# A change to a kernel

A Trainium2 kernel in Tile. Each change is traced through the code before it is run; then its result is given, and at the end why.

## The inputs

From the reference program:

~~~python
D_MODEL = 2048
BATCH = 1
SEQ = 256
DEPTH = 1
CHUNK = 64
Q_BLOCK = 128
PLE_DIM = 256
NORM_EPS = 1e-6
RW_HEADS = 16
RW_HEAD_DIM = 64
RW_WIDTH = RW_HEADS * RW_HEAD_DIM
RW_DECAY_LORA = 64
RW_A_LORA = 64
RW_GATE_LORA = 160
RW_GN_EPS = 64e-5
RW_COLS = 3 * RW_WIDTH + RW_DECAY_LORA + RW_A_LORA + RW_GATE_LORA
RW_SPLITS = (RW_WIDTH, 2 * RW_WIDTH, 3 * RW_WIDTH, 3 * RW_WIDTH + RW_DECAY_LORA, 3 * RW_WIDTH + RW_DECAY_LORA + RW_A_LORA)
MLA_HEADS = 8
MLA_Q_RANK = 512
MLA_KV_RANK = 512
MLA_NOPE = 128
MLA_ROPE = 64
MLA_V = 128
MLA_COLS = MLA_Q_RANK + MLA_KV_RANK + MLA_ROPE
ROPE_BASE = 10000.0
GATE_COLS = 2 * D_MODEL
IN_COLS = RW_COLS + MLA_COLS + GATE_COLS
D_FF = 5632
CONV_W = 3
kernel_name = 'hybrid_rwkv7_mla_convffn_block'
~~~

The reference program's inputs, by name, type and shape:

~~~text
x: float32 [1, 256, 2048]
p: float32 [1, 1, 256, 256]
positions: int32 [1, 256]
pre_mix_norm: float32 [1, 2048]
w_in: float32 [1, 2048, 8544]
rw_mu: float32 [1, 3360]
rw_w0: float32 [1, 1024]
rw_w2: float32 [1, 64, 1024]
rw_a0: float32 [1, 1024]
rw_a2: float32 [1, 64, 1024]
rw_g2: float32 [1, 160, 1024]
rw_k_k: float32 [1, 1024]
rw_k_a: float32 [1, 1024]
rw_r_k: float32 [1, 16, 64]
rw_lnx_w: float32 [1, 1024]
rw_lnx_b: float32 [1, 1024]
mla_q_norm: float32 [1, 512]
mla_w_q_up: float32 [1, 512, 1536]
mla_kv_norm: float32 [1, 512]
mla_w_kv_up: float32 [1, 512, 2048]
w_branch_rw: float32 [1, 1024, 2048]
w_branch_mla: float32 [1, 1024, 2048]
w_out: float32 [1, 2048, 2048]
post_mix_norm: float32 [1, 2048]
pre_ffn_norm: float32 [1, 2048]
w_up: float32 [1, 2048, 11264]
conv_w: float32 [1, 3, 11264]
conv_b: float32 [1, 11264]
w_down: float32 [1, 5632, 2048]
post_ffn_norm: float32 [1, 2048]
w_ple: float32 [1, 256, 2048]
w_ple_gate: float32 [1, 2048, 2048]
ple_norm: float32 [1, 2048]
~~~

## The kernel

This version passes the check below. Parts that the changes do not touch are left out, as marked.

~~~python
from contextlib import ExitStack, nullcontext
from itertools import chain
import numpy as np
import concourse.bass as bass
import concourse.tile as tile
from concourse import mybir
F32 = mybir.dt.float32
F32R = mybir.dt.float32r
I32 = mybir.dt.int32
AF = mybir.ActivationFunctionType
ALU = mybir.AluOpType
AX = mybir.AxisListType
PSUM = bass.MemoryType.PSUM
P = 128
T = 256
D = 2048
KB = D // P
C = 64
NCH = T // C
NPAIR = 8
NFF = 44
WC = 1024
NH = 8
DS = float(np.exp(-0.5))
STEP, CHUNK, SUB = 2.4, 2.8, 1.56
NONE, READY, FREE, HOLD, AHEAD, TAIL = 0, 2, 3, 5, 6, 7
INV_FREQ = [1.0, 0.7498942017555237, 0.5623413324356079, 0.4216965138912201, 0.3162277638912201, 0.23713737726211548,
# ... lines 28 to 33 left out
_VEC = [("g_pre", 16), ("g_ffn", 16), ("mu", 27), ("w0", 8), ("a0", 8), ("k_k", 8), ("k_a", 8), ("r_k", 8),
# ... lines 35 to 39 left out
NV = _n
_CST = [("ident", 128), ("bones", 128), ("gmask", 128), ("lm", 32), ("m16", 4), ("m32", 2), ("i16", 16),
        ("smask", 256), ("hsel", 2)]
_CSM = [("ones", 2), ("amask", 384), ("freq", 1)]
# ... lines 44 to 51 left out
NM = _n
def _consts():
    c, mc = np.zeros((128, NC_), np.float32), np.zeros((128, NM), np.float32)
    def put(k, a):
        d, o = (c, CO) if k in CO else (mc, MO)
        d[:, o[k]:o[k] + a.shape[1]] = a
    i = np.arange(128)
    put("ident", np.eye(128))
    blk = (i[:, None] // 64 == i[None, :] // 64)
    put("bones", blk * 1.0)
# ... lines 62 to 75 left out
    put("freq", np.tile(np.array(INV_FREQ, np.float32), 4)[:, None])
    return c, mc
_TWO_PI = 2.0 * np.pi
def _bits(v, n):
    m, e = np.frexp(v)
    return float(np.ldexp(np.floor(m * 2 ** n), e - n))
# ... lines 82 to 85 left out
MAGIC = 12582912.0
PIMAX = 3.1415925
def hybrid_block(tc, A):
    nc = tc.nc
    es = ExitStack()
    mm = nc.tensor.matmul
    act = nc.scalar.activation
    tt = nc.vector.tensor_tensor
    ts = nc.vector.tensor_scalar
    stt = nc.vector.scalar_tensor_tensor
    cp = es.enter_context(tc.tile_pool(name="cp", bufs=1))
    cst = cp.tile([P, NC_], F32, name="cst")
    vec = cp.tile([P, NV], F32, name="vec")
    def V(k, i=0, n=1):
        return vec[:, VO[k] + i:VO[k] + i + n]
    def K(k, i=0, n=128):
        return cst[:, CO[k] + i:CO[k] + i + n]
    st = cp.tile([P, 64], F32, name="st")
    sp = es.enter_context(tc.tile_pool(name="sp", bufs=4))
    wp = es.enter_context(tc.tile_pool(name="wp", bufs=2))
    nch = [0]
    def wchunk(ap, k, keep=None):
        nch[0] += 1
        h, l = [], []
        with tc.high_priority(None if nch[0] > 8 else 0):
            raw = wp.tile([P, WC], F32, name="raw", bufs=3)
            nc.sync.dma_start(raw[:], ap)
            for c in range(0, WC, 512):
                if keep is None:
                    hi = wp.tile([P, 512], F32R, name="hi", bufs=5)
                    lo = wp.tile([P, 512], F32R, name="lo", bufs=5)
                else:
                    hi, lo = keep(c // 512)
                nc.scalar.copy(hi[:], raw[:, c:c + 512])
                tt(out=lo[:], in0=raw[:, c:c + 512], in1=hi[:].bitcast(F32), op=ALU.subtract)
                h.append(hi)
                l.append(lo)
        def cols(s):
            def at(i, c, n):
                c += i * (WC // k)
                return s[c // 512][:, c % 512:c % 512 + n]
            return at
        return cols(h), cols(l)
    def split(hi, lo, src):
        act(hi, src, AF.Copy)
        tt(out=lo, in0=src, in1=hi.bitcast(F32), op=ALU.subtract)
    def fm(ps, parts, cols, first, last):
        for x, (hi, lo, mov) in enumerate(parts):
            for i in range(len(mov)):
                for c, col in enumerate(cols):
                    mm(ps[:, c, :], hi(i, col, P), mov[i][2], start=first and x == 0 and i == 0, stop=False)
        for x, (hi, lo, mov) in enumerate(parts):
            for i in range(len(mov)):
                for c, col in enumerate(cols):
                    mm(ps[:, c, 0:T], lo(i, col, P), mov[i][0], start=False,
                       stop=last and x == len(parts) - 1 and i == len(mov) - 1)
    def fm3(ps, hi, lo, cols, mov, first, last):
        n, m = len(mov), len(cols)
        for i in range(n):
            for c, col in enumerate(cols):
                f, l = first and c == 0 and i == 0, last and c == m - 1 and i == n - 1
                mm(ps[:, c, :], hi(i, col, P), mov[i][:, 0:T], start=f, stop=False)
                mm(ps[:, c, :], hi(i, col, P), mov[i][:, T:2 * T], start=False, stop=False)
                mm(ps[:, c, :], lo(i, col, P), mov[i][:, 0:T], start=False, stop=l)
            yield 1
    def tm(ps, hi, lo, sta, first, last, tok=(0, 1), halves=False):
        n = len(sta)
        for i in range(n):
            f, l = first and i == 0, last and i == n - 1
            for t in tok:
                h, x = sta[i][:, t * P:t * P + P], sta[i][:, T + t * P:T + t * P + P]
                n_ = 256 if halves and t == 1 else 512
                for g, b in enumerate(ps[t]):
                    if b is not None:
                        mm(b[:, 0:n_], h, hi(i, g * n_, n_), start=f, stop=False)
                for g, b in enumerate(ps[t]):
                    if b is not None:
                        mm(b[:, 0:n_], h, lo(i, g * n_, n_), start=False, stop=False)
                for g, b in enumerate(ps[t]):
                    if b is not None:
                        mm(b[:, 0:n_], x, hi(i, g * n_, n_), start=False, stop=l)
    RA, RB = 1.681914091, 0.703952253
    def rsqrt(dst, v, w):
        t, p = w
        ts(out=dst.bitcast(I32), in0=v.bitcast(I32), scalar1=-0.5, scalar2=float(0x5F1FFFF9), op0=ALU.mult, op1=ALU.add)
        if dst.shape[1] == 1:
            ts(out=t, in0=dst, scalar1=dst, scalar2=v, op0=ALU.mult, op1=ALU.mult)
        else:
            tt(out=t, in0=dst, in1=dst, op=ALU.mult)
            tt(out=t, in0=t, in1=v, op=ALU.mult)
        stt(out=dst, in0=t, scalar=-RA / RB, in1=dst, op0=ALU.add, op1=ALU.mult)
        if dst.shape[1] == 1:
            ts(out=t, in0=dst, scalar1=dst, scalar2=v, op0=ALU.mult, op1=ALU.mult)
        else:
            tt(out=t, in0=dst, in1=dst, op=ALU.mult)
            tt(out=t, in0=t, in1=v, op=ALU.mult)
        ts(out=p, in0=t, scalar1=-0.375 * RB ** 5, scalar2=1.25 * RB ** 3, op0=ALU.mult, op1=ALU.add)
        tt(out=p, in0=p, in1=t, op=ALU.mult)
        stt(out=dst, in0=p, scalar=-1.875 * RB, in1=dst, op0=ALU.add, op1=ALU.mult)
    def rstd_col(dst, ss, n):
        v = sp.tile([P, 6], F32, name="rv")
        w = dst.shape[1]
        ts(out=v[:, 0:w], in0=ss, scalar1=1.0 / n, scalar2=1e-6, op0=ALU.mult, op1=ALU.add)
        rsqrt(dst, v[:, 0:w], (v[:, 2:2 + w], v[:, 4:4 + w]))
    def to_fm(ptile, dst, rows, gain, kbs):
        for k in range(kbs[0], kbs[1], 2):
            ps = ptile("tr")
            for kb in (k, k + 1):
                o = ps[:, (kb - k) * T:(kb - k) * T + T]
                for t in range(2):
                    nc.tensor.transpose(o[:, t * P:t * P + P], rows[:, t, kb * P:kb * P + P], ident)
                if gain is not None:
                    g = V(gain, kb)
                    a = act(dst[kb][0], o, AF.Copy, scale=g)
                    v = stt(out=dst[kb][1], in0=o, scalar=g, in1=dst[kb][0].bitcast(F32),
                            op0=ALU.mult, op1=ALU.subtract)
            if gain is None:
                o = ps[:].rearrange("p (k t) -> p k t", k=2)
                hi, lo = (two(dst[k][x], dst[k + 1][x]) for x in range(2))
                a = act(hi, o, AF.Copy)
                v = tt(out=lo, in0=o, in1=hi.bitcast(F32), op=ALU.subtract)
        return a, v
    ident = K("ident")
    esp = ExitStack()
    big = es.enter_context(tc.tile_pool(name="big", bufs=1))
    def act_tile(nm, o=0):
        t = big.tile([P, KB * 2 * T + 128], F32R, name=nm, tag="act")
        return [(t[:, x:x + T], t[:, x + T:x + 2 * T], t[:, x:x + 2 * T]) for x in range(o, o + KB * 2 * T, 2 * T)]
    def two(a, b):
        return bass.AP(a.tensor, a.offset, [a.ap[0], [b.offset - a.offset, 2], a.ap[1]])
    def row_tile(nm, s, shape=None, dt=F32):
        return big.tile(shape or [P, 2, D], dt, name=nm, tag=f"row{s}")
    def y_tile(nm):
        return row_tile(nm, 1, [P, 16 * T + 128], F32R)[:, 8:8 + 16 * T].rearrange("p (b t) -> p b t", b=8)
    uT = act_tile("uT", 8)
    psd = esp.enter_context(tc.tile_pool(name="psd", bufs=4, space=PSUM))
    pss = esp.enter_context(tc.tile_pool(name="pss", bufs=2, space=PSUM))
    nsm = [0]
    def small(nm, par=None):
        if par is None:
            par = nsm[0] % 2
            nsm[0] += 1
        return pss.tile([P, 512], F32, name=nm, tag=f"s{par}")
    xT = row_tile("xT", 0, [P, KB, T])
    def x_load(eng, kb, n):
        eng.dma_start(xT[:, kb:kb + n, :], A["xT"][kb // 4].rearrange("p (k t) -> p k t", k=4)[:, kb % 4:kb % 4 + n, :])
    def x_split(kb):
        g = V("g_pre", kb)
        act(uT[kb][0], xT[:, kb, :], AF.Copy, scale=g)
        stt(out=uT[kb][1], in0=xT[:, kb, :], scalar=g, in1=uT[kb][0].bitcast(F32),
            op0=ALU.mult, op1=ALU.subtract)
    def x_part(q):
        x_load(nc.sync, 4 * q, 4)
        for kb in range(4 * q, 4 * q + 4):
            x_split(kb)
    xn = row_tile("xn", 1)
    xr = A["x"].rearrange("(t p) d -> p t d", p=P)
    def stat_part(i):
        t, c = i // 2, slice(i % 2 * 1024, i % 2 * 1024 + 1024)
        x = xn[:, t, c]
        nc.sync.dma_start(x, xr[:, t, c])
        act(x, x, AF.Square, accum_out=st[:, i:i + 1])
    umov = [b[2] for b in uT]
    es_z = ExitStack()
    zp = es_z.enter_context(tc.tile_pool(name="zp", bufs=2, side="right"))
    es_e = ExitStack()
    mp = es_e.enter_context(tc.tile_pool(name="mp", bufs=1))
    mp.tile([P, 8], F32, name="off")
    def e1(nm, shape=None, dt=F32):
        return mp.tile(shape or [P, T], dt, name=nm, tag="e1", bufs=5)
    def e2(nm, shape=None, dt=F32):
        return mp.tile(shape or [P, 2 * T], dt, name=nm, tag="e2", bufs=17)
    def dense(mov, chunks, kc, ahead=None, cols=(0, P)):
        ps = psd.tile([P, 2, T], F32, name="d")
        n = len(chunks)
        for q, ap in enumerate(chunks):
            if ahead is not None:
                ahead(q)
            hi, lo = early.pop() if early else wchunk(ap, kc)
            yield from fm3(ps, hi, lo, cols, mov[kc * q:kc * q + kc], q == 0, q == n - 1)
        return ps
    def win_duo(i, ahead=None):
        return dense(umov, [A["w_in"][i, q] for q in range(4)], 4, ahead)
    def run(g):
        while True:
            try:
                next(g)
            except StopIteration as e:
                return e.value
    def weave(chains, work, units):
        due = 0.0
        while chains:
            chains = [g for g in chains if next(g, None) is not None]
            due += units
            while due >= 1.0:
                due -= 1.0
                next(work, None)
    def evac(out, ps, **k):
        with tc.high_priority():
            act(out, ps, AF.Copy, **k)
    def rw_mix(ps, i, dst, nb=2):
        with tc.high_priority():
            for c in range(nb):
                act(dst[:, c, :], ps[:, c, :], AF.Copy, scale=omu[:, i + c:i + c + 1])
                stt(out=dst[:, c, 1:T], in0=ps[:, c, 0:T - 1], scalar=V("mu", i + c), in1=dst[:, c, 1:T],
                    op0=ALU.mult, op1=ALU.add)
    def scaled(out, ps, nb=2):
        evac(out, ps)
        tt(out=out, in0=out, in1=rsb[:].unsqueeze(1).to_broadcast([P, nb, T]), op=ALU.mult)
    def bcast(col, dst):
        rb = e1("rb", [P, 2, P])
        for t in range(2):
            act(rb[:, t, :], col[:, t:t + 1].to_broadcast([P, P]), AF.Copy)
        rs = small("rs")
        for t in range(2):
            nc.tensor.transpose(rs[:, t * P:t * P + P], rb[:, t, :], ident)
        if dst is None:
            return rs[:, 0:T]
        act(dst, rs[:, 0:T], AF.Copy)
# ... lines 305 to 317 left out
    def latent_norm(z, pq, gain):
        s2 = sp.tile([P, 2], F32, name="s2")
        ss = sp.tile([P, 2], F32, name="ss")
        nc.vector.tensor_copy(ss[:], pq[:, 0:4].rearrange("p (t n) -> p t n", t=2)[:, :, 0])
        tt(out=ss[:], in0=ss[:], in1=st[:, 8:10], op=ALU.mult)
        rstd_col(s2[:], ss[:], 512)
        tt(out=s2[:], in0=s2[:], in1=st[:, 6:8], op=ALU.mult)
        rs = bcast(s2, None)
        out = []
        for b in range(4):
# ... lines 328 to 330 left out
            split(o[:, 0:T], o[:, T:2 * T], n[:])
            out.append(o[:])
        return out
    warm = e2("warm")
    nc.vector.memset(warm[:, 0:P], 0.0)
    pw = small("warm")
    for _ in range(9):
        mm(pw[:, 0:P], warm[:, 0:P], warm[:, 0:P], start=True, stop=True)
    raw = wp.tile([P, WC], F32, name="raw", bufs=3)
    x_load(nc.sync, 0, 1)
    nc.scalar.dma_start(vec[:, 0:KB], A["vec"][:, 0:KB])
    nc.sync.dma_start(raw[:, 0:512], A["w_in"][1, 0][:, 0:512])
    x_load(nc.scalar, 1, 1)
    nc.sync.dma_start(raw[:, 512:WC], A["w_in"][1, 0][:, 512:WC])
    x_load(nc.scalar, 2, 1)
    x_load(nc.scalar, 3, 1)
    nc.vector.memset(st[:, 60:61], 1.0)
    act(st[:, 61:62], st[:, 60:61], AF.Copy)
    h, l = [], []
    for c in range(2):
        x_split(c)
        hi = wp.tile([P, 512], F32R, name="hi", bufs=5)
        lo = wp.tile([P, 512], F32R, name="lo", bufs=5)
        split(hi[:], lo[:], raw[:, 512 * c:512 * c + 512])
        h.append(hi)
        l.append(lo)
    for kb in (2, 3):
        x_split(kb)
    early = [[lambda i, c, n, s=s: s[(c + 256 * i) // 512][:, (c + 256 * i) % 512:(c + 256 * i) % 512 + n] for s in (h, l)]]
    cm = mp.tile([P, NM], F32, name="cm")
    def KM(k, n=128, i=0):
        return cm[:, MO[k] + i:MO[k] + i + n]
    def first(q):
        if q:
            x_part(q)
    pos_i = e1("pos_i", dt=I32)
    def second(q):
        if q == 0:
            nc.sync.dma_start(cst[:, 0:P], A["cst"][:, 0:P])
        elif q == 1:
            nc.sync.dma_start(pos_i[:], A["positions"].partition_broadcast(P))
        elif q == 3:
            stat_part(0)
    def third(q):
        if q == 0:
            nc.sync.dma_start(cm[:], A["cm"])
        elif q % 2:
            stat_part(1 + q // 2)
    def fourth(q):
        if q == 0:
            nc.sync.dma_start(vec[:, KB:], A["vec"][:, KB:])
        elif q == 1:
            stat_part(3)
        elif q == 2:
            nc.sync.dma_start(cst[:, P:NC_], A["cst"][:, P:NC_])
    def by_turns(gens, n):
        out = {}
        while len(out) < len(gens):
            for g in gens:
                for _ in range(n):
                    if g not in out:
                        try:
                            next(g)
                        except StopIteration as e:
                            out[g] = e.value
        return [out[g] for g in gens]
# ... lines 397 to 400 left out
    cosT = mp.tile([P, T], F32, name="cosT")
    sinT = mp.tile([P, T], F32, name="sinT")
    ang = e1("ang")
    nc.vector.tensor_copy(ang[:], pos_i[:])
    ts(out=ang[:], in0=ang[:], scalar1=KM("freq", 1), scalar2=None, op0=ALU.mult)
    def reduce_by(dst, src, period, shift):
        nt = e1("nt")
        ts(out=nt[:], in0=src, scalar1=1.0 / (_TWO_PI * period), scalar2=shift, op0=ALU.mult, op1=ALU.add)
        ts(out=nt[:], in0=nt[:], scalar1=MAGIC, scalar2=None, op0=ALU.add)
        ts(out=nt[:], in0=nt[:], scalar1=MAGIC, scalar2=None, op0=ALU.subtract)
        for i, c in enumerate((PI1, PI2, PI3, PI4)):
            stt(out=dst, in0=nt[:], scalar=-c * period, in1=src if i == 0 else dst, op0=ALU.mult, op1=ALU.add)
# ... lines 413 to 415 left out
    ts(out=red[:], in0=red[:], scalar1=PIMAX, scalar2=-PIMAX, op0=ALU.min, op1=ALU.max)
# ... lines 417 to 419 left out
    ts(out=red2[:], in0=red2[:], scalar1=float(np.pi / 2), scalar2=None, op0=ALU.add)
    ts(out=red2[:], in0=red2[:], scalar1=PIMAX, scalar2=-PIMAX, op0=ALU.min, op1=ALU.max)
    act(cosT[:], red2[:], AF.Sin)
    hw0 = cp.tile([P, 8], F32, name="hw0")
    ha0 = cp.tile([P, 8], F32, name="ha0")
    oka = cp.tile([P, 8], F32, name="oka")
    ts(out=hw0[:], in0=V("w0", 0, 8), scalar1=0.5, scalar2=None, op0=ALU.mult)
    ts(out=ha0[:], in0=V("a0", 0, 8), scalar1=0.5, scalar2=None, op0=ALU.mult)
    ts(out=oka[:], in0=V("k_a", 0, 8), scalar1=-1.0, scalar2=1.0, op0=ALU.mult, op1=ALU.add)
    omu = cp.tile([P, 27], F32, name="omu")
    ts(out=omu[:], in0=V("mu", 0, 27), scalar1=-1.0, scalar2=1.0, op0=ALU.mult, op1=ALU.add)
# ... lines 431 to 435 left out
    LM = zp.tile([P, 7, T], F32R, name="LM", bufs=1)
    akv = latent(lat[2:4])
    ps = run(dense(umov, [A["w_in1"][q] for q in range(2)], 8, cols=(0,)))
    rsb = mp.tile([P, T], F32, name="rsb")
# ... lines 440 to 452 left out
    zz = [[zp.tile([P, 2, T], F32, name="z0")], [], [], []]
# ... lines 454 to 457 left out
    ts(out=lora[:, 1, :], in0=lora[:, 1, :], scalar1=0.5, scalar2=0.5, op0=ALU.mult, op1=ALU.add)
    ts(out=lora[0:32, 2, :], in0=lora[0:32, 2, :], scalar1=0.5, scalar2=0.5, op0=ALU.mult, op1=ALU.add)
# ... lines 460 to 468 left out
    Q = [slice(32 * i, 32 * i + 32) for i in range(4)]
    for i in (0, 2):
        ts(out=sinT[Q[i]], in0=sinT[Q[i]], scalar1=-1.0, scalar2=None, op0=ALU.mult)
    kpe = [mp.tile([P, T], F32, name=f"kpe{i}") for i in range(2)]
# ... lines 473 to 482 left out
    def up2(ap, lat):
        ps = yield from dense(lat, [ap], 4)
        o = e2("upo", [P, 2, T])
        evac(o[:], ps[:])
        return o
    def u_part(q):
        for kb in range(4 * q, 4 * q + 4):
            stt(out=xT[:, kb, :], in0=xT[:, kb, :], scalar=V("g_pre", kb), in1=rsb[:], op0=ALU.mult, op1=ALU.mult)
        for kb in range(4 * q, 4 * q + 4, 2):
            split(*(two(uT[kb][x], uT[kb + 1][x]) for x in range(2)), xT[:, kb:kb + 2, :])
    qp = []
    for j in range(2):
# ... lines 495 to 499 left out
        a = mp.tile([P, 2, T], F32, name=f"qp{j}")
# ... lines 501 to 505 left out
    for g in range(2):
        pv = [[psd.tile([P, 512], F32, name=f"dv{t}", tag="d")] for t in range(2)]
# ... lines 508 to 514 left out
    SC = float(192.0 ** -0.5)
    mix = row_tile("mix", 0, [P, KB, T])
    ymla = y_tile("ymla")
    def attention(h, q, k):
        pr = []
        for qi in range(2):
# ... lines 521 to 527 left out
            m = mp.tile([P, 4], F32, name="m", bufs=4)
# ... lines 529 to 544 left out
        po = small("po")
# ... lines 546 to 550 left out
    def rw_in(q, zz, blocks=range(3)):
        for b in blocks:
            ps = yield from win_duo(5 + 3 * q + b)
            z = zp.tile([P, 2, T], F32, name=f"z{b}")
            rw_mix(ps, 3 + 8 * b + 2 * q, z[:])
            zz.append(z)
    rw0 = chain(rw_in(0, zz[0], (1, 2)), rw_in(1, zz[1], (0,)))
    qk = []
    def qk_up(g):
        q = yield from up2(A["w_q"][g], cq)
        k = yield from up2(A["w_kv"][g], ckv)
        qk.append((q, k))
    run(qk_up(0))
    for g in range(4):
        def work(g=g):
            if g < 3:
                yield from qk_up(g + 1)
            for _ in range(12):
                next(rw0, None)
                yield 1
# ... lines 571 to 575 left out
    def branch_mla(j):
        pb = yield from dense(ym, [A["w_bm"][j, q] for q in range(2)], 4)
        evac(mix[:, 2 * j:2 * j + 2, :], pb[:], scale=0.5)
# ... lines 579 to 581 left out
    ep = es_e.enter_context(tc.tile_pool(name="ep", bufs=1))
    Xbs, krs = [[ep.tile([P, NCH, 2, C], F32, name=f"{nm}{i}") for i in range(2)] for nm in ("Xb", "kb")]
    for n in Xbs + krs:
        nc.gpsimd.memset(n[:], 0.0)
    rp16 = ep.tile([P, 16, 2 * NCH * 16], F32, name="rp16")
    nc.gpsimd.memset(rp16[:, 15, :], 1.0)
    def bc(ap, n):
        return ap.unsqueeze(1).to_broadcast([P, n, P])
    def rw_pair(J, j, k, r, v):
        par = j % 2
        def e1(nm, shape=None, dt=F32):
            return ep.tile(shape or [P, T], dt, name=nm, tag=f"e1{par}", bufs=7)
        def e2(nm, shape=None, dt=F32):
            return ep.tile(shape or [P, 2 * T], dt, name=nm, tag=f"e2{par}", bufs=3)
        def small(nm):
            return pss.tile([P, 512], F32, name=nm, tag=f"s{par}")
        c4 = lambda ap: ap.rearrange("p (c n) -> p c n", c=NCH)
        heads = ((0, slice(0, 64)), (1, slice(64, 128)))
        lwr = ep.tile([P, 4, P], F32, name="lwr", tag="lwr", bufs=2)
        nc.scalar.dma_start(lwr[:], A["w_lora"][j].rearrange("p (a n) -> p a n", a=4))
        yield NONE, STEP
        lws = ep.tile([P, 2, P], F32R, name="lws", tag="lws", bufs=2)
# ... lines 604 to 623 left out
        pp = ep.tile([P, NCH, C + 1], F32, name=f"pp{par}", bufs=2)
# ... lines 625 to 639 left out
        if par == 0:
            J["nv"] = sp.tile([P, 4, 2, 4], F32, name="nv")
        nv = J["nv"]
        ts(out=nv[:, 0, par, :], in0=pq[:, 0:4], scalar1=1e-24, scalar2=None, op0=ALU.max)
# ... lines 644 to 657 left out
        bk = ep.tile([P, NCH, 3 * C], F32, name=f"bk{par}", bufs=1)
        kr = ep.tile([P, NCH, P], F32, name=f"kr{par}", bufs=1)
# ... lines 660 to 681 left out
        gm = ep.tile([P, NCH, 2, 2, C], F32, name=f"gm{par}", bufs=1)
        n = ep.tile([P, NCH, C], F32, name=f"n{par}", bufs=1)
        kb, Xb = krs[par], Xbs[par]
# ... lines 685 to 706 left out
        if par == 0:
            J["dg"] = ep.tile([P, 2, NCH, 16], F32, name="dg", tag="dg", bufs=1)
            J["xc"] = ep.tile([P, 2, NCH, 16], F32, name="xc", bufs=1)
# ... lines 710 to 724 left out
        for t in range(1, 16):
            if par == 1:
                pd = ep.tile([P, 2 * NCH, 16], F32, name="pd", tag="dg", bufs=1)
# ... lines 728 to 731 left out
        lgs = ep.tile([P, 3, P], F32R, name="lgs", bufs=2)
# ... lines 733 to 736 left out
        Xc = ep.tile([P, NCH, 32], F32, name=f"Xc{par}", bufs=1)
# ... lines 738 to 741 left out
        Q = [slice(32 * i, 32 * i + 32) for i in range(4)]
        def each(nm, tiles, lhsT, rhs):
            ps = small(nm)
            for c in range(NCH):
                for i, o in tiles:
                    mm(ps[Q[o], 32 * c:32 * c + 32], lhsT(i, c), rhs[Q[i], c, :], start=True, stop=True)
            return ps[:, 0:P].rearrange("p (c n) -> p c n", c=NCH)
        YH = e1("YH")
        Y, H = [YH[:, P * i:P * i + P].rearrange("p (c n) -> p c n", c=NCH) for i in range(2)]
# ... lines 751 to 756 left out
        yield NONE, STEP
        px = each("px", own, lambda i, c: H[Q[i], c, :], Xc)
        with tc.high_priority():
            tt(out=Xc[:], in0=Xc[:], in1=px, op=ALU.subtract)
            nc.vector.transpose(out=Y, in_=Xc[:])
        for i in range(4):
            nc.gpsimd.tensor_copy(Xb[Q[i], :, i // 2, i % 2 * 32:i % 2 * 32 + 32], Xc[Q[i]])
        yield NONE, STEP
        ph = each("ph", [(0, 1), (2, 3)], lambda i, c: n[Q[i], c, 32:64], Y)
        with tc.high_priority():
            act(H[Q[1]], ph[Q[1]], AF.Copy)
            nc.vector.tensor_copy(H[Q[3]], ph[Q[3]])
        yield NONE, STEP
        px = each("px", [(1, 0), (3, 2)], lambda i, c: H[Q[i], c, :], Xc)
        act(Xb[Q[0], :, 0, 32:64], px[Q[0]], AF.Copy, scale=-1.0)
        ts(out=Xb[Q[2], :, 1, 32:64], in0=px[Q[2]], scalar1=-1.0, scalar2=None, op0=ALU.mult)
        yield NONE, STEP
        bt = e2("bt", [P, NCH, 2, C])
        for h in range(2):
            hs = slice(64 * h, 64 * h + 64)
            pb = small("pb")
            for c in range(NCH):
                nc.tensor.transpose(pb[:, c * C:c * C + C], bk[hs, c, h * C:h * C + 2 * C], ident[hs, hs])
            o = pb[:, 0:T].rearrange("p (c n) -> p c n", c=NCH)
            act(bt[:, :, h, :], o, AF.Copy) if h == 0 else nc.vector.tensor_copy(bt[:, :, h, :], o)
        yield FREE, STEP
        sv = e2("sv", [P, NCH, 2, C])
        av = e2("av", [P, NCH, 2, C])
        pv = small("pv")
        two = lambda ap: ap.rearrange("p h n -> p (h n)")
        for c in range(NCH):
            nc.tensor.transpose(pv[:, c * P:c * P + P], two(vw[:, c]), ident)
        with tc.high_priority():
            act(sv[:].rearrange("p c h n -> p (c h n)"), pv[:], AF.Copy)
        nc.gpsimd.tensor_copy(av[:], sv[:])
        R = ep.tile([P, C], F32, name=f"R{par}", bufs=1)
        lo_, hi_ = slice(0, 64), slice(64, 128)
        yield NONE, STEP
        for c in range(NCH):
            yield NONE, CHUNK
            pc = small("pc")
            b = lambda i: pc[:, i * P:i * P + P]
            o = lambda i, h, hs: pc[hs, i * P + h * C:i * P + h * C + C]
            mm(b(0), two(gm[:, c, 0]), two(sv[:, c]), start=True, stop=True)
            act(R[lo_, :], o(0, 0, lo_), AF.Copy)
            act(R[hi_, :], o(0, 1, hi_), AF.Copy)
            yield NONE, CHUNK
            mm(pc[:, P:P + C], two(Xb[:, c]), R[:], start=True, stop=True)
            act(av[lo_, c, 0, :], o(1, 0, lo_), AF.Copy, scale=-1.0)
            act(av[hi_, c, 1, :], o(1, 0, hi_), AF.Copy, scale=-1.0)
            if c < NCH - 1:
                pC = pp[:, c, C:C + 1]
                s0 = ep.tile([P, 2, C], F32, name=f"s0{par}", bufs=1)
                act(two(s0[:]), two(sv[:, c]), AF.Copy, scale=pC)
            yield NONE, CHUNK
            if c < NCH - 1:
                mm(b(2), two(bt[:, c]), two(av[:, c]), start=True, stop=True)
                for h, hs in heads:
                    stt(out=sv[hs, c + 1, h, :], in0=o(2, h, hs), scalar=pC[hs], in1=s0[hs, h, :],
                        op0=ALU.mult, op1=ALU.add)
        y = e1("y", [P, NCH, C])
        py = small("yc")
        for c in range(NCH):
            for lt, rt in ((kb[:, c], sv), (gm[:, c, 1], av))[c == 0:]:
                for h, hs in heads:
                    mm(py[hs, c * C:c * C + C], lt[:, h, :], rt[:, c, h, :], start=rt is sv or c == 0, stop=rt is av)
        act(y[:], cc(py), AF.Copy)
        yield TAIL, STEP
        if par == 0:
            J["gs"] = sp.tile([P, 5, 2, NCH], F32, name="gs")
        gs = J["gs"][:, :, par]
        bc4 = lambda ap: ap.unsqueeze(2).to_broadcast([P, NCH, C])
        nc.vector.tensor_reduce(out=gs[:, 0, :], in_=y[:], axis=AX.X, op=ALU.add)
        ts(out=gs[:, 0, :], in0=gs[:, 0, :], scalar1=1.0 / C, scalar2=None, op0=ALU.mult)
        tt(out=y[:], in0=y[:], in1=bc4(gs[:, 0, :]), op=ALU.subtract)
        yield NONE, STEP
        sq = e1("sq1", [P, NCH, C])
        act(sq[:], y[:], AF.Square)
        nc.vector.tensor_reduce(out=gs[:, 1, :], in_=sq[:], axis=AX.X, op=ALU.add)
        ts(out=gs[:, 1, :], in0=gs[:, 1, :], scalar1=1.0 / C, scalar2=64e-5, op0=ALU.mult, op1=ALU.add)
        yield NONE, STEP
        if par == 1:
# ... lines 839 to 846 left out
        for c in range(NCH):
            for hs in (lo_, hi_):
                mm(pm[hs, c * C:c * C + C], y[hs, c, :], ident[hs, hs], start=c == 0, stop=c == NCH - 1)
        y = e1("yf")
        act(y[:], pm[:, 0:T], AF.Identity, scale=V("lnx_w", j), bias=V("lnx_b", j))
# ... lines 852 to 854 left out
        pg = small("pgt")
        mm(pg[:, 0:T], lgs[:, 0, :], LM[:, 3, :], start=True, stop=False)
        mm(pg[:, 0:T], lgs[:, 0, :], LM[:, 4, :], start=False, stop=False)
        mm(pg[:, 0:T], lgs[:, 2, :], LM[:, 3, :], start=False, stop=False)
        mm(pg[:, 0:T], lgs[0:96, 1, :], LM[0:96, 5, :], start=False, stop=True)
        tt(out=y[:], in0=y[:], in1=pg[:, 0:T], op=ALU.mult)
        split(yrw[:, j, 0:T], yrw[:, j, T:2 * T], y[:])
    def gate(i, tag="zt"):
        g = zp.tile([P, 2, T], F32, name="g", tag=tag)
        ps = yield from win_duo(i)
        with tc.high_priority():
            act(g[:], ps[:], AF.Tanh, scale=0.5)
        return g
    def gate_mla(j):
        g = yield from gate(25 + j)
        m = mix[:, 2 * j:2 * j + 2, :]
        stt(out=m, in0=g[:], scalar=1.0, in1=m, op0=ALU.add, op1=ALU.mult)
    grw = []
    TAGS = ["z0", "z1", "z2"] * 2 + ["zt"] * 2
    def dense_work():
# ... lines 875 to 885 left out
        for j in range(8):
            g = yield from gate(17 + j, TAGS[j])
            act(g[:], g[:], AF.Copy, scale=0.5, bias=0.5)
            grw.append(g)
    work = dense_work()
    def duo(q):
        while len(zz[q]) < 3:
            next(work)
        J = {}
        return [rw_pair(J, 2 * q + c, *[z[:, c, :] for z in zz[q]]) for c in range(2)]
    due = 0.0
    cur, nxt, old, mark, free, q = duo(0), [], [], 0, False, 0
    while cur or old:
        if old:
            m = [next(g, None) for g in old][0]
            if m is None:
                old = []
        if cur:
            m = [next(g, None) for g in cur][0]
            if m[0] == AHEAD and q < 3:
                q += 1
                nxt, mark = duo(q), 0
            free = free or m[0] == FREE
            if m[0] == TAIL:
                assert not old
                old, cur = cur, []
        if nxt and mark != READY and (mark != HOLD or free):
            mark = [next(g, None) for g in nxt][0][0]
        if nxt and mark == READY and not cur:
            cur, nxt, free = nxt, [], False
        due += m[1] if m else STEP
        while due >= 1.0:
            due -= 1.0
# ... lines 919 to 922 left out
    pe = es_t.enter_context(tc.tile_pool(name="pe", bufs=1))
    e = pe.tile([P, 2, D], F32, name="e")
    pS = pe.tile([P, 2, 2 * T], F32R, name="pS")
# ... lines 926 to 929 left out
    gtp = es_m.enter_context(tc.tile_pool(name="gtp", bufs=2))
    mixs = es_m.enter_context(tc.tile_pool(name="mxp", bufs=1)).tile([P, KB, 2 * T], F32R, name="mixs")
    yr = [yrw[:, b, :] for b in range(8)]
    for j in range(8):
        g = grw[j]
        pb = run(dense(yr, [A["w_br"][j, q] for q in range(2)], 4))
        d = slice(2 * j, 2 * j + 2)
        t3 = gtp.tile([P, 2, T], F32, name="g3")
        with tc.high_priority():
            tt(out=t3[:], in0=g[:], in1=pb[:], op=ALU.mult)
        (tt if j >= 6 else nc.gpsimd.tensor_tensor)(out=t3[:], in0=t3[:], in1=mix[:, d, :], op=ALU.add)
        def mixed(t3=t3, d=d):
            split(mixs[:, d, 0:T], mixs[:, d, T:2 * T], t3[:])
        if j < 7:
            mixed()
    es_z.close()
    esp.close()
    SIDE0 = [lambda: None] * 6
    def queued(ins):
        return nullcontext() if ins is None else tc.issue_after(ins.ins)
    def tm_all(pool, w, stat, done, late=0, keep=None, side=(), after=None):
        side = list(side)
        n = w.shape[0] // 2
        q = 0
        for gs, kc in (((0, 1), 1), ((2,), 2), ((3,), 2)):
            ps = [[pool.tile([P, 512], F32, name=f"e{t}" if g == 2 else f"o{t}{g % 3}") for g in gs] for t in range(2)]
            held = []
            if gs == (3,) and late:
                ps[1].append(pool.tile([P, 512], F32, name="o11"))
            for k in range(0, n, kc):
                own = gs == (3,) and k >= n - late
                if side:
                    side.pop(0)()
                with queued(after[q] if after and q < 2 else None):
                    hi, lo = wchunk(w[q], kc, (lambda c, k=k: keep(k - n + late + c)) if own and keep else None)
                q += 1
                a = (ps, hi, lo, [stat(k + c) for c in range(kc)], k == 0, k + kc == n)
                tm(*a, (0,) if own else (0, 1), gs == (3,) and late)
                if own:
                    held.append(a)
            for t in range(2):
                if t == 1 and held:
                    for c in range(2):
                        for p_, *r in held:
                            tm([None, [b if i == c else None for i, b in enumerate(p_[1])]], *r, (1,), True)
                        done(1, 3, ps[1][c], 256 * c)
                    continue
                for g, b in zip(gs, ps[t]):
                    done(t, g, b)
    def load(dst, src):
        return lambda: nc.sync.dma_start(dst, src)
    def gain_bc(pool, ap, name="gbc"):
        g = pool.tile([P, D], F32, name=name)
        return g, [load(g[:, c:c + 1024], ap[c:c + 1024].partition_broadcast(P)) for c in range(0, D, 1024)]
    def col4(c0):
        return st[:, c0:c0 + 8].rearrange("p (t g) -> p t g", t=2)
    def post(gb, mg, gbc, c0):
        late = []
        def done(t, g, b):
            junk = gb.tile([P, 512], F32, name="junk", bufs=2)
            cs_ = slice(g * 512, g * 512 + 512)
            with tc.high_priority():
                act(junk[:], b[:], AF.Square, accum_out=col4(c0)[:, t, g:g + 1])
                def gained():
                    tt(out=mg[:, t, cs_], in0=b[:], in1=gbc[:, cs_], op=ALU.mult)
                if g < 3:
                    gained()
                else:
                    late.append(gained)
                if len(late) == 2:
                    rstd4(st[:, c0 + 8:c0 + 10], c0)
                    for q in late:
                        q()
        return done
    def rstd4(r, c0):
        nc.vector.tensor_reduce(out=r, in_=col4(c0), axis=AX.X, op=ALU.add)
        rstd_col(r, r, D)
    def post_rows(h, mg, c0, dst, gain):
        r = st[:, c0 + 8:c0 + 10]
        for g in range(4):
            cs_ = slice(g * 512, g * 512 + 512)
            for t in range(2):
                i = stt(out=h[:, t, cs_], in0=mg[:, t, cs_], scalar=r[:, t:t + 1], in1=h[:, t, cs_], op0=ALU.mult, op1=ALU.add)
                if g == 0:
                    rows = i
            a, v = to_fm(lambda nm: trp.tile([P, 512], F32, name=nm), dst, h, gain, (4 * g, 4 * g + 4))
            if g == 0:
                order = [rows, v]
        return order + [a]
    trp = es_t.enter_context(tc.tile_pool(name="trp", bufs=2, space=PSUM))
    def embed(pool, gs):
        for g in gs:
            hi, lo = wchunk(A["w_ple"][g], 2)
            ps = [[pool.tile([P, 512], F32, name=f"e{t}")] for t in range(2)]
            tm(ps, hi, lo, [pS[:, 0, :], pS[:, 1, :]], True, True)
            for t in range(2):
                act(e[:, t, g * 512:g * 512 + 512], ps[t][0][:], AF.Copy, scale=0.5)
# ... lines 1027 to 1031 left out
    with tc.tile_pool(name="gb", bufs=1) as gb, tc.tile_pool(name="pso", bufs=1, space=PSUM, reuse_waits="tile") as pso:
        gbc, gl = gain_bc(gb, A["g_pm"])
        for t in range(2):
            pso.tile([P, 512], F32, name=f"e{t}")
        tm_all(pso, A["w_out"], lambda kb: mixs[:, kb, :], post(gb, mg, gbc, 8), side=SIDE0[:1] + [mixed] + SIDE0[2:] + gl + late_x)
        rows = post_rows(h, mg, 8, u2, "g_ffn")
        embed(pso, (0, 1))
    es_m.close()
    es_f = ExitStack()
    fp = es_f.enter_context(tc.tile_pool(name="fp", bufs=1))
    f = fp.tile([P, NFF, T], F32, name="f")
    es_g = ExitStack()
    es_g.enter_context(tc.tile_pool(name="pad", bufs=1, side="right")).tile([P, 72], F32, name="pad")
    fsp = es_g.enter_context(tc.tile_pool(name="fs", bufs=4, side="right"))
    gb = es_g.enter_context(tc.tile_pool(name="gb2", bufs=1, side="right"))
    with tc.tile_pool(name="fw", bufs=2) as fw, tc.tile_pool(name="psu", bufs=3, space=PSUM, reuse_waits="tile") as psu:
        u2m = u2
        zc = [fp.tile([P, 2, T + 2], F32, name=f"zc{i}") for i in range(2)]
        for z in zc:
            nc.gpsimd.memset(z[:, :, 0:2], 0.0)
        def conv_sum(j, ps):
            z = zc[j % 2]
            y = fw.tile([P, 2, T], F32, name="cy")
            with tc.high_priority():
                act(y[:], ps[:, :, 0:T], AF.Copy)
                tt(out=z[:, :, 2:T + 2], in0=ps[:, :, T:2 * T], in1=y[:], op=ALU.add)
        def conv(j):
            z = zc[j % 2]
            y = fw.tile([P, 2, T], F32, name="cy")
            tt(out=z[:, :, 2:T + 2], in0=z[:, :, 2:T + 2], in1=u2s[:].unsqueeze(1).to_broadcast([P, 2, T]), op=ALU.mult)
            for c in range(2):
                m = j + NFF * c
                act(y[:, c, :], z[:, c, 2:T + 2], AF.Identity, bias=V("cb", m), scale=V("cw2", m))
                stt(out=y[:, c, :], in0=z[:, c, 1:T + 1], scalar=V("cw1", m), in1=y[:, c, :], op0=ALU.mult, op1=ALU.add)
                stt(out=y[:, c, :], in0=z[:, c, 0:T], scalar=V("cw0", m), in1=y[:, c, :], op0=ALU.mult, op1=ALU.add)
            act(y[:, 0, :], y[:, 0, :], AF.Gelu_apprx_tanh)
            tt(out=f[:, j, :], in0=y[:, 0, :], in1=y[:, 1, :], op=ALU.mult)
        highs = row_tile("highs", 1, [P, 16 * T + 128], F32R)[:, 8:8 + 16 * T].rearrange("p (b n) -> p b n", b=8)
        pu, parts = {}, []
        for n, (j, q) in enumerate([(j, q) for q in range(4) for j in range(3)] + [(j, q) for j in range(3, NFF) for q in range(4)]):
            if q == 0:
                pu[j] = psu.tile([P, 2, 512], F32, name="d")
            ps = pu[j]
            with queued(rows[n] if n < 2 else None):
                keep = None if j < 3 else lambda c: (highs[:, 2 * q + c, :],
                                                     wp.tile([P, 512], F32R, name=("hi", "lo")[c], bufs=5))
                parts.append((*wchunk(A["w_up"][j, q], 4, keep), u2m[4 * q:4 * q + 4]))
            if j < 3 or q == 3:
                fm(ps, parts, [0, P], j > 2 or q == 0, q == 3)
                parts = []
            if j < 2 and q == 3:
                conv_sum(j, ps)
            if (j, q) == (0, 3):
                with queued(rows[2]):
                    for t in range(2):
                        for g in range(4):
                            junk = gb.tile([P, 512], F32, name="junk", bufs=2)
                            act(junk[:], h[:, t, g * 512:g * 512 + 512], AF.Square, accum_out=col4(18)[:, t, g:g + 1])
                r = st[:, 26:28]
                rstd4(r, 18)
            if (j, q) == (3, 0):
                rbr = fp.tile([P, 2, P], F32, name="rbr")
                for t in range(2):
                    act(rbr[:, t, :], r[:, t:t + 1].to_broadcast([P, P]), AF.Copy)
                prb = trp.tile([P, 512], F32, name="tr")
                for t in range(2):
                    nc.tensor.transpose(prb[:, t * P:t * P + P], rbr[:, t, :], ident)
                u2s = fp.tile([P, T], F32, name="u2s")
                act(u2s[:], prb[:, 0:T], AF.Copy)
# ... lines 1101 to 1106 left out
                conv(j)
    mg = row_tile("mg2", 1)
    h2 = act_tile("h2T")
    with tc.tile_pool(name="psw", bufs=1, space=PSUM, reuse_waits="tile") as psw:
        gbc, gl = gain_bc(gb, A["g_pf"])
        gple, gl2 = gain_bc(gb, A["g_pl"], "gple")
        def f_split(kb):
            s = fsp.tile([P, 2 * T], F32R, name="fsplit")
            split(s[:, 0:T], s[:, T:2 * T], f[:, kb, :])
            return s
        tm_all(psw, A["w_down"], f_split, post(gb, mg, gbc, 28), side=SIDE0 + gl + gl2)
        rows = post_rows(h, mg, 28, h2, None)
        embed(psw, (2, 3))
        orow = A["out"].rearrange("(t p) d -> p t d", p=P)
        def gated(t, g, b, c=None):
            end = c is not None
            cs_ = slice(g * 512 + (c or 0), g * 512 + (c + 256 if end else 512))
            n = 256 if end else 512
            x, b = e[:, t, cs_], b[:, 0:n]
            if g == 3 and t == 0:
                tt(out=eg[:], in0=e[:, 1, cs_], in1=gple[:, cs_], op=ALU.mult)
            th = gb.tile([P, 512], F32, name="th", tag="junk", bufs=2)
            junk = gb.tile([P, 512], F32, name="junk", bufs=2)
            with tc.high_priority():
                act(th[:, 0:n], b, AF.Tanh, scale=0.5)
                stt(out=x, in0=th[:, 0:n], scalar=1.0, in1=x, op0=ALU.add, op1=ALU.mult)
                if c == 256:
                    act(junk[:, 0:n], x, AF.Square, scale=float(D ** -0.5), accum_out=st[:, 48:49])
                else:
                    act(junk[:, 0:n], x, AF.Square, accum_out=col4(38)[:, t, g:g + 1])
                if end:
                    y = eg[:, c:c + 256]
                    stt(out=y, in0=th[:, 0:n], scalar=1.0, in1=y, op0=ALU.add, op1=ALU.mult)
                else:
                    tt(out=x, in0=x, in1=gple[:, cs_], op=ALU.mult)
                if g == 3 and t == 0:
                    finish(0)
                elif c == 0:
                    nc.vector.tensor_reduce(out=st[:, 49:50], in_=col4(38)[:, 1, :], axis=AX.X, op=ALU.add)
                    ts(out=st[:, 49:50], in0=st[:, 49:50], scalar1=1.0 / D, scalar2=1e-6, op0=ALU.mult, op1=ALU.add)
                elif c == 256:
                    last_rows()
        def out_rows(t, a, r, q):
            o, x = h[:, t, a:a + 512], eg[:] if t == 1 and a == D - 512 else e[:, t, a:a + 512]
            stt(out=o, in0=x, scalar=r, in1=o, op0=ALU.mult, op1=ALU.add)
            q.dma_start(orow[:, t, a:a + 512], o)
        def finish(t):
            r = st[:, 46 + t:47 + t]
            nc.vector.tensor_reduce(out=r, in_=col4(38)[:, t, :], axis=AX.X, op=ALU.add)
            rstd_col(r, r, D)
            for a in range(0, D, 512):
                out_rows(t, a, r, nc.scalar if a % 1024 else nc.sync)
        def last_rows():
            r, po = st[:, 47:48], [psw.tile([P, 512], F32, name=nm) for nm in ("o01", "e0")]
            for i in range(2):
                mm(po[i][:, 0:256], ident, h[:, 1, 256 * i:256 * i + 256], start=True, stop=False)
            nc.gpsimd.tensor_tensor(out=st[:, 48:49], in0=st[:, 48:49], in1=st[:, 49:50], op=ALU.add)
            nc.gpsimd.tensor_tensor(out=r, in0=st[:, 48:49], in1=mhalf[:], op=ALU.pow)
            act(rd[:], ident, AF.Copy, scale=r)
            for i in range(2):
                a = slice(256 * i, 256 * i + 256)
                mm(po[i][:, 0:256], rd[:], e[:, 1, a], start=False, stop=True)
                act(h[:, 1, a], po[i][:, 0:256], AF.Copy)
            nc.scalar.dma_start(orow[:, 1, 0:512], h[:, 1, 0:512])
            for a in (512, 1024, 1536):
                out_rows(1, a, r, nc.sync)
        es_f.close()
        es_f = ExitStack()
        lp = es_f.enter_context(tc.tile_pool(name="late", bufs=1, reuse_waits="tile"))
        late = lp.tile([P, 10, 2, 512], F32R, name="late")
        eg = lp.tile([P, 512], F32, name="eg")
        rd = lp.tile([P, P], F32, name="rd")
        mhalf = lp.tile([P, 1], F32, name="mhalf")
        nc.gpsimd.memset(mhalf[:], -0.5)
        tm_all(psw, A["w_pg"], lambda kb: h2[kb][2], gated, 10, lambda i: (late[:, i, 0, :], late[:, i, 1, :]),
               after=rows)
    es_f.close()
    es_g.close()
    es_t.close()
    es.close()
def _layout(I):
    A = {}
    f = lambda k: np.asarray(I[k])[0]
    A["xT"] = np.ascontiguousarray(np.asarray(I["x"])[0].reshape(T, 4, 4, P).transpose(1, 3, 2, 0).reshape(4, P, 4 * T))
    A["x"] = np.ascontiguousarray(np.asarray(I["x"])[0])
    A["pT"] = np.ascontiguousarray(f("p")[0].T)
    A["positions"] = np.ascontiguousarray(np.asarray(I["positions"])[0].astype(np.int32, copy=False))
    A["cst"], A["cm"] = _consts()
    i = np.arange(P)
    vec = np.zeros((P, NV), np.float32)
    def cols(k, a):
        a = np.asarray(a).reshape(-1, P).T
        vec[:, VO[k]:VO[k] + a.shape[1]] = a
# ... lines 1200 to 1212 left out
    def stat(w, blocks, kc):
        kb = w.shape[0] // P
        out = np.empty((len(blocks), kb // kc, P, kc, 2, P), np.float32)
        wr = w.reshape(kb // kc, kc, P, w.shape[1])
        for i, b in enumerate(blocks):
            for c in range(2):
                out[i, :, :, :, c, :] = wr[:, :, :, b[c]:b[c] + P].transpose(0, 2, 1, 3)
        return out.reshape(len(blocks), kb // kc, P, kc * 2 * P)
# ... lines 1221 to 1223 left out
    for q in range(4):
        for b in (1024, 0, 2048):
            blocks.append((b + 256 * q, b + 256 * q + P))
    blocks += [(o + 1088 + 256 * i, o + 1088 + 256 * i + P) for i in range(16)]
    A["w_in"] = stat(w, blocks, 4)
# ... lines 1229 to 1234 left out
    for j in range(8):
        c = slice(j * P, j * P + P)
        wl[j, :, 0], wl[j, :, 1] = np.tile(w2[:, c], (2, 1)), np.tile(a2[:, c], (2, 1))
        wl[j, :, 2], wl[j, 0:96, 3] = g2[0:128, c], np.tile(g2[128:160, c], (3, 1))
# ... lines 1239 to 1250 left out
    def mov(w):
        r = w.reshape(-1, P, D)
        q = w.reshape(-1, 2, P, D)
        return np.concatenate([r[:, :, 0:1024]] + [q[:, :, :, c:c + 512].transpose(0, 2, 1, 3).reshape(-1, P, 1024)
                                                  for c in (1024, 1536)], 0)
    A["w_out"], A["w_down"], A["w_pg"] = mov(f("w_out")), mov(f("w_down")), mov(f("w_ple_gate"))
    A["w_up"] = stat(f("w_up"), [(P * j, 5632 + P * j) for j in range(NFF)], 4)
    A["w_ple"] = np.ascontiguousarray(f("w_ple").reshape(2, P, 4, 512).transpose(2, 1, 0, 3).reshape(4, P, 1024))
    A["g_pm"], A["g_pf"], A["g_pl"] = f("post_mix_norm"), f("post_ffn_norm"), f("ple_norm")
    return {k: np.ascontiguousarray(v) for k, v in A.items()}
def kernel(**inputs):
    import concourse.bacc as bacc
    from concourse.bass_utils import run_bass_kernel_spmd
    arrays = _layout(inputs)
    nc = bacc.Bacc("TRN2", target_bir_lowering=False, num_devices=1)
    A = {k: nc.dram_tensor(f"in_{k}", a.shape, mybir.dt.from_np(a.dtype), kind="ExternalInput").ap()
         for k, a in arrays.items()}
    A["out"] = nc.dram_tensor("out_0", (T, D), F32, kind="ExternalOutput").ap()
    with tile.TileContext(nc) as tc:
        hybrid_block(tc, A)
    r = run_bass_kernel_spmd(nc, [{f"in_{k}": a for k, a in arrays.items()}], core_ids=[0])
    return r.results[0]["out_0"].reshape(1, T, D)
~~~

## The check

Each version is built for the chip and then run in the instruction-level simulator with its race detector on. The run must end, and the outputs must be finite and agree with the reference within bounds. A version can fail by a data race, a semaphore race, a deadlock, NaN or inf, wrong values, a read of memory that it has not written, or a refusal by the build. The simulator fills memory that was never written with NaN and refuses most reads of bytes that still belong to an earlier tile. Tile gives a tile its slot at its first write; tiles of one tag take their slots in the order in which the code first writes them, while other ready work may be reordered; a deadlock over slots is found when the kernel is built.

## Change 1, to the kernel above

~~~diff
--- before.py
+++ after.py
@@ -163,7 +163,8 @@
                         mm(b[:, 0:n_], h, lo(i, g * n_, n_), start=False, stop=False)
                 for g, b in enumerate(ps[t]):
                     if b is not None:
-                        mm(b[:, 0:n_], x, hi(i, g * n_, n_), start=False, stop=l)
+                        r = mm(b[:, 0:n_], x, hi(i, g * n_, n_), start=False, stop=l)
+        return r
     RA, RB = 1.681914091, 0.703952253
     def rsqrt(dst, v, w):
         t, p = w
@@ -945,6 +946,7 @@
     es_z.close()
     esp.close()
     SIDE0 = [lambda: None] * 6
+    end = []
     def queued(ins):
         return nullcontext() if ins is None else tc.issue_after(ins.ins)
     def tm_all(pool, w, stat, done, late=0, keep=None, side=(), after=None):
@@ -971,7 +973,7 @@
                 if t == 1 and held:
                     for c in range(2):
                         for p_, *r in held:
-                            tm([None, [b if i == c else None for i, b in enumerate(p_[1])]], *r, (1,), True)
+                            end.append(tm([None, [b if i == c else None for i, b in enumerate(p_[1])]], *r, (1,), True))
                         done(1, 3, ps[1][c], 256 * c)
                     continue
                 for g, b in zip(gs, ps[t]):
@@ -1119,9 +1121,9 @@
         embed(psw, (2, 3))
         orow = A["out"].rearrange("(t p) d -> p t d", p=P)
         def gated(t, g, b, c=None):
-            end = c is not None
-            cs_ = slice(g * 512 + (c or 0), g * 512 + (c + 256 if end else 512))
-            n = 256 if end else 512
+            half = c is not None
+            cs_ = slice(g * 512 + (c or 0), g * 512 + (c + 256 if half else 512))
+            n = 256 if half else 512
             x, b = e[:, t, cs_], b[:, 0:n]
             if g == 3 and t == 0:
                 tt(out=eg[:], in0=e[:, 1, cs_], in1=gple[:, cs_], op=ALU.mult)
@@ -1134,32 +1136,35 @@
                     act(junk[:, 0:n], x, AF.Square, scale=float(D ** -0.5), accum_out=st[:, 48:49])
                 else:
                     act(junk[:, 0:n], x, AF.Square, accum_out=col4(38)[:, t, g:g + 1])
-                if end:
+                if half:
                     y = eg[:, c:c + 256]
                     stt(out=y, in0=th[:, 0:n], scalar=1.0, in1=y, op0=ALU.add, op1=ALU.mult)
                 else:
                     tt(out=x, in0=x, in1=gple[:, cs_], op=ALU.mult)
                 if g == 3 and t == 0:
-                    finish(0)
+                    first_rows()
                 elif c == 0:
-                    nc.vector.tensor_reduce(out=st[:, 49:50], in_=col4(38)[:, 1, :], axis=AX.X, op=ALU.add)
-                    ts(out=st[:, 49:50], in0=st[:, 49:50], scalar1=1.0 / D, scalar2=1e-6, op0=ALU.mult, op1=ALU.add)
+                    mean(st[:, 49:50], 1)
                 elif c == 256:
                     last_rows()
-        def out_rows(t, a, r, q):
+        def out_rows(t, a, r):
             o, x = h[:, t, a:a + 512], eg[:] if t == 1 and a == D - 512 else e[:, t, a:a + 512]
             stt(out=o, in0=x, scalar=r, in1=o, op0=ALU.mult, op1=ALU.add)
-            q.dma_start(orow[:, t, a:a + 512], o)
-        def finish(t):
-            r = st[:, 46 + t:47 + t]
+            nc.sync.dma_start(orow[:, t, a:a + 512], o)
+        def mean(r, t):
             nc.vector.tensor_reduce(out=r, in_=col4(38)[:, t, :], axis=AX.X, op=ALU.add)
-            rstd_col(r, r, D)
+            ts(out=r, in0=r, scalar1=1.0 / D, scalar2=1e-6, op0=ALU.mult, op1=ALU.add)
+        def first_rows():
+            r = st[:, 46:47]
+            mean(r, t)
+            nc.gpsimd.tensor_tensor(out=r, in0=r, in1=mhalf[:], op=ALU.pow)
             for a in range(0, D, 512):
-                out_rows(t, a, r, nc.scalar if a % 1024 else nc.sync)
+                out_rows(0, a, r)
         def last_rows():
             r, po = st[:, 47:48], [psw.tile([P, 512], F32, name=nm) for nm in ("o01", "e0")]
-            for i in range(2):
-                mm(po[i][:, 0:256], ident, h[:, 1, 256 * i:256 * i + 256], start=True, stop=False)
+            with queued(end[-1]):
+                for i in range(2):
+                    mm(po[i][:, 0:256], ident, h[:, 1, 256 * i:256 * i + 256], start=True, stop=False)
             nc.gpsimd.tensor_tensor(out=st[:, 48:49], in0=st[:, 48:49], in1=st[:, 49:50], op=ALU.add)
             nc.gpsimd.tensor_tensor(out=r, in0=st[:, 48:49], in1=mhalf[:], op=ALU.pow)
             act(rd[:], ident, AF.Copy, scale=r)
@@ -1169,16 +1174,16 @@
                 act(h[:, 1, a], po[i][:, 0:256], AF.Copy)
             nc.scalar.dma_start(orow[:, 1, 0:512], h[:, 1, 0:512])
             for a in (512, 1024, 1536):
-                out_rows(1, a, r, nc.sync)
+                out_rows(1, a, r)
         es_f.close()
         es_f = ExitStack()
         lp = es_f.enter_context(tc.tile_pool(name="late", bufs=1, reuse_waits="tile"))
-        late = lp.tile([P, 10, 2, 512], F32R, name="late")
+        late = lp.tile([P, 12, 2, 512], F32R, name="late")
         eg = lp.tile([P, 512], F32, name="eg")
         rd = lp.tile([P, P], F32, name="rd")
         mhalf = lp.tile([P, 1], F32, name="mhalf")
         nc.gpsimd.memset(mhalf[:], -0.5)
-        tm_all(psw, A["w_pg"], lambda kb: h2[kb][2], gated, 10, lambda i: (late[:, i, 0, :], late[:, i, 1, :]),
+        tm_all(psw, A["w_pg"], lambda kb: h2[kb][2], gated, 12, lambda i: (late[:, i, 0, :], late[:, i, 1, :]),
                after=rows)
     es_f.close()
     es_g.close()
~~~

### Trace

1. Hunks, in order.
 - `tm` keeps the last `mm(...)` result in `r` and returns it.
 - `end = []` is created in `hybrid_block`.
 - `tm_all` appends the result of each held `tm` call to `end`.
 - In `gated`, the local `end` becomes `half`. The call `finish(0)` becomes `first_rows()`, and the two mean lines for `c == 0` become `mean(st[:, 49:50], 1)`.
 - `out_rows` loses its queue argument and uses `nc.sync`.
 - `finish(t)` is replaced by `mean(r, t)` as a helper and by `first_rows()`, which takes no argument and uses a GpSimd `pow` with `mhalf`.
 - `last_rows` wraps its two identity matmuls into banks `o01` and `e0` in `queued(end[-1])`.
 - `late` grows from 10 to 12 blocks, and the `late` argument goes from 10 to 12.

2. Is `r` always bound in `tm`? Ordinary calls have at least one non-None bank per token. For held calls `sta` has two entries, `tok` is `(1,)`, and the bank list is `[b0, None]` for c = 0 and `[None, b1]` for c = 1. Exactly one `mm` runs in the third loop per trip, so `r` is bound. The name is local to `tm`, and callers that ignore the return value are unaffected.

3. Is `end` filled before `end[-1]`? In the `w_pg` pass, `gs == (3,)`, n = 16, kc = 2, late = 12, so `own = k >= 4`, true for k = 4, 6, ..., 14: six held entries. For c = 0 six results are appended, then `done(1, 3, ps[1][0], 0)` runs. For c = 1 six more follow, then `done(1, 3, ps[1][1], 256)` reaches `last_rows`. `end[-1]` is then the twelfth result, a matmul into `o11`. Only this pass has `late`, so nothing else appends. The rename to `half` in `gated` also keeps the list from being shadowed.

4. Could the new ordering close a cycle? The two identity matmuls are placed after a matmul on the same engine. They write new tiles `o01` (last user g = 1, t = 0) and `e0` (last user g = 2, t = 0). Both were evacuated by earlier `gated` calls, which need nothing from the identity matmuls. The held matmuls write `o11`, read `late` and `h2`, and do not depend on `po`. The edge points from earlier to later work, so there is no cycle.

5. `late` indices: `keep(k - n + late + c)` gives k = 4: 0 and 1; k = 8: 4 and 5; k = 14: 10 and 11. The tile has 12 blocks, so the last index fits. Each block holds hi and lo of 512 columns; for kc = 2, `WC // k` is 512, so `at(i, 0, 512)` and `at(i, 256, 256)` for the halves select block i within bounds.

6. Space on that side: `late` takes 12 * 2 * 512 * 4 = 49152 bytes per partition, `eg` 2048, `rd` 512, `mhalf` 32 padded: 51744. The closed `fp` held `f` 45056, two `zc` of 2064 (2080 padded), `rbr` 1024, `u2s` 1024: 51264 in printed lines. During the up-projection, `fw` with two `cy` of 2048 stood beside it: 55360. The new pool is 480 bytes above `fp` alone and below that earlier peak. The whole total cannot be formed, since some allocations are left out, so no refusal follows.

7. `mean(st[:, 49:50], 1)` for c = 0 reads `col4(38)[:, 1, :]`, that is columns 42 to 45. Column 45 was just written by the Square of c = 0 with `accum_out=col4(38)[:, 1, 3:4]`, and the c = 256 half goes to column 48. The expressions equal the removed lines.

8. The Pool `pow` in `first_rows`: `r` and `mhalf` are SBUF fp32 [P, 1], the same form as the `pow` in `last_rows`. `mhalf` is memset before `tm_all`. GpSimd touches no PSUM here, and Tile adds the waits from the Vector engine to Pool and back. The removed `rstd_col` also scaled by 1/D and added 1e-6, which `mean` now does.

9. `out_rows(0, a, r)` runs for a = 0, 512, 1024, 1536 and uses `e[:, 0, ...]`. The DMAs move to one queue, each with its own destination columns. `eg` is chosen only for t = 1. This is closed by `o, x = h[:, t, a:a + 512], eg[:] if t == 1 and a == D - 512 else ...`.

10. What is `t` in `first_rows`? The function is `def first_rows():` with `r = st[:, 46:47]` and `mean(r, t)`. It has no parameter and assigns no `t`. The `t` of `gated` is that function's parameter; `first_rows` is a sibling nested in `hybrid_block`, so Python does not look there. The name resolves to `hybrid_block`'s own `t`. That local exists: `for t in range(2): pso.tile(...)`, and later `for t in range(2): nc.tensor.transpose(prb...)` in the up loop. After such a loop it is 1, and no printed statement of `hybrid_block` rebinds it before `tm_all`; loops in nested functions have their own `t`. Lines 1101 to 1106 are left out, and nothing about them is assumed beyond the printed binding. There is no NameError; the value is 1.

11. So `mean(r, 1)` reduces `col4(38)[:, 1, :]`, columns 42, 43, 44, 45, instead of 38 to 41. When does this run? At g = 3, t = 0, before t = 1 enters its held branch. Columns 42, 43, 44 were written by g = 0, 1, 2 at t = 1. Column 45 is written by the c = 0 call, which the code issues later; the reduce comes first in program order, so Tile makes the write wait for it rather than the other way round.

12. Does an earlier line write column 45? Apart from `col4(38)`, printed users of `st` are 0 to 3, 6 to 9, `col4(8)` with 16 and 17, `col4(18)` with 26 and 27, `col4(28)` with 36 and 37, then 46 to 49, 60 and 61. None covers 45, and `st` is never memset as a whole. The read is of never-written bytes, filled with NaN. The sum, the `pow`, and all four `out_rows` for rows 0 to 127 would then carry NaN. Even with finite bytes it would be the statistic of the wrong token half.

13. Forecast. The ordering edge, the larger `late`, and the Pool `pow` hold up. The stray `t` is certain on every schedule: the reduce in `first_rows` reads column 45 of `st` before anything writes it. The read of unwritten memory is met first, with NaN as its consequence, and wrong statistics behind that.

Verdict before the run: it reads memory that it has not written, or goes out of bounds (chance of passing: 4 in 100).

### Result

The version read memory that it had not written, or went out of bounds.

~~~text
RuntimeError: Attempt to read data for sbuf tensor st_60 (id: 8) accessed memory that's partially uninitialized
~~~

## Trying a fix

Steps 10 to 12 found this fault: the name t in first_rows is the outer loop's 1, so mean reduces columns 42 to 45 of st before column 45 is written, and the message names st_60 as partially uninitialized. The repair must pass token half 0; the other call of mean already passes a literal.

~~~diff
--- before.py
+++ after.py
@@ -1157,5 +1157,5 @@
         def first_rows():
             r = st[:, 46:47]
-            mean(r, t)
+            mean(r, 0)
             nc.gpsimd.tensor_tensor(out=r, in0=r, in1=mhalf[:], op=ALU.pow)
             for a in range(0, D, 512):
~~~

With 0, the reduce covers columns 38 to 41, all written by the Square calls of token half 0 up to g = 3, and r in column 46 serves rows 0 to 127. No tile, count or space total changes. The remaining risk is the rest of the run, which the first fault hid, with these in place, all past the build already: the held count of 12 with the hi and lo buffers, the pool of 51744 bytes, and the ordering edge on end[-1]. The trace found all of these sound in the printed lines. Chance of passing: 87 in 100.

The patched version passed the check.

The run confirms that the change passes with `mean(r, 0)`; the patched version was not run on a chip. The patch cures the fault and gives up nothing of the change. No other printed call needs it. The forecast's "held count of 12" is wrong: `held` has six entries, and 12 is the block count of `late`. The trace also did not count the `hi` and `lo` buffers that the forecast says it found sound.

## Why change 1 failed

The rule is Python name scope, read from the code: a nested function finds a free name in the function that encloses its definition, not in its caller. Before the change, `finish(0)` passed `t` as an argument, which protected these lines. The check's rule on unwritten reads then applies, as Tile keeps a read ahead of a later write.

The output on a chip would be wrong too (not run): the `e` term of tokens 0 to 127 would be scaled by the other half's partial statistic plus leftover bytes.

The trace in hindsight. Steps 10 to 12 decided it. One slip, without effect on the argument: step 4 says that the held matmuls write `o11`, but the six held calls of c = 0 write `o10`; only those of c = 1 write `o11`. Recounts agree: n = 16, six held entries, which give six results per half and twelve in all, blocks 0 to 11, 51744 against 51264 bytes. The value 1 leaned on the left-out lines 1101 to 1106 not rebinding `t`; the message fits that. The pass of the patched version shows that the larger `late`, the `queued(end[-1])` edge and the Pool `pow` were together acceptable to the check. The patch also removes the wrong-half statistic that stood behind the unwritten read.

To carry over. When a refactor drops a parameter from a nested function, resolve every name its body still uses: an outer loop variable of the same name can stand in silently and select a different slice, here one not yet written.
